# A change to a kernel

A Trainium2 kernel in Tile for eight cores. Each change is traced through the code before it is run; then its result is given, and at the end why.

## The inputs

From the reference program:

~~~python
D_MODEL = 1024
BATCH = 1
SEQ = 1024
DEPTH = 1
EXPAND = 2
D_MIX = EXPAND * D_MODEL
HEAD_DIM = 64
D_SSD = D_MIX // 2
D_SB = D_MIX - D_SSD
N_SSD_HEADS = D_SSD // HEAD_DIM
N_SB_HEADS = D_SB // HEAD_DIM
SSD_GROUPS = 2
SSD_STATE = 128
CONV_WIDTH = 4
D_CONV = D_SSD + 2 * SSD_GROUPS * SSD_STATE
SSD_CHUNK = 128
SB_BLOCK = 128
D_FF = -(-8 * D_MODEL // (3 * 256)) * 256
N_MOD = 6
EPS = 1e-6
IN_SPLITS = [int(s) for s in np.cumsum([D_SSD, D_CONV, N_SSD_HEADS, D_SB, D_SB])]
D_IN_PROJ = IN_SPLITS[-1] + D_SB
kernel_name = "hymba_ssd_stickbreaking_adaln_block"
_drawn_inputs = setup_float32
def setup_float32(seed: int = 0) -> dict:
    key = jax.random.key(0)
    ks = jax.random.split(key, 24)
    f32 = jnp.float32
    nrm = lambda k, shape, s: jax.random.normal(k, shape, f32) * s
    dt0 = jnp.exp(jax.random.uniform(ks[8], (DEPTH, N_SSD_HEADS), f32,
                                     float(np.log(1e-3)), float(np.log(1e-1))))
    dt_bias = dt0 + jnp.log(-jnp.expm1(-dt0))
    return {
        "x": nrm(ks[0], (BATCH, SEQ, D_MODEL), 1.0),
        "c": nrm(ks[1], (BATCH, D_MODEL), 1.0),
        "w_ada": nrm(ks[2], (DEPTH, D_MODEL, N_MOD * D_MODEL), 0.5 * D_MODEL ** -0.5),
        "b_ada": nrm(ks[3], (DEPTH, N_MOD * D_MODEL), 0.01),
        "norm1_w": 1.0 + nrm(ks[4], (DEPTH, D_MODEL), 0.02),
        "w_in": nrm(ks[5], (DEPTH, D_MODEL, D_IN_PROJ), D_MODEL ** -0.5),
        "conv_w": nrm(ks[6], (DEPTH, CONV_WIDTH, D_CONV), CONV_WIDTH ** -0.5),
        "conv_b": nrm(ks[7], (DEPTH, D_CONV), 0.01),
        "dt_bias": dt_bias,
        "a_log": jnp.log(jax.random.uniform(ks[9], (DEPTH, N_SSD_HEADS), f32, 1.0, 16.0)),
        "d_skip": 1.0 + nrm(ks[10], (DEPTH, N_SSD_HEADS), 0.02),
        "ssd_norm_w": 1.0 + nrm(ks[11], (DEPTH, D_SSD), 0.02),
        "q_norm_w": 1.0 + nrm(ks[12], (DEPTH, HEAD_DIM), 0.02),
        "k_norm_w": 1.0 + nrm(ks[13], (DEPTH, HEAD_DIM), 0.02),
        "w_out": nrm(ks[14], (DEPTH, D_MIX, D_MODEL), D_MIX ** -0.5),
        "norm2_w": 1.0 + nrm(ks[15], (DEPTH, D_MODEL), 0.02),
        "w_gate": nrm(ks[16], (DEPTH, D_MODEL, D_FF), D_MODEL ** -0.5),
        "w_up": nrm(ks[17], (DEPTH, D_MODEL, D_FF), D_MODEL ** -0.5),
        "w_down": nrm(ks[18], (DEPTH, D_FF, D_MODEL), D_FF ** -0.5),
    }
def setup_float32(seed=0):
    import zlib
    import numpy as np
    out = dict(_drawn_inputs(seed))
    spreads = {}
    factors = {'b_ada': 4.602,
     'norm1_w': 8.0,
     'conv_b': 47.218,
     'd_skip': 64.0,
     'ssd_norm_w': 24.376,
     'q_norm_w': 8.0,
     'k_norm_w': 8.0,
     'norm2_w': 8.0}
    for name, (base, spread) in spreads.items():
        noise = np.random.default_rng([zlib.crc32(name.encode()), seed]).standard_normal(out[name].shape)
        drawn = base * np.exp(spread * noise) if base else spread * noise
        out[name] = __import__('jax').numpy.asarray(drawn.astype(out[name].dtype))
    for name, factor in factors.items():
        out[name] = (out[name] * factor).astype(out[name].dtype)
    return out
def setup_inputs():
    return {k: jnp.asarray(v).astype(jnp.bfloat16) for k, v in setup_float32(0).items()}
~~~

## The kernel

This version passes the check below.

~~~python
from concourse import mybir
import concourse.bass as bass
import contextlib
F = mybir.dt.float32
B = mybir.dt.bfloat16
A = mybir.ActivationFunctionType
O = mybir.AluOpType
AX = mybir.AxisListType
RG = [list(range(8))]
MESH = ("core_a", "core_b", "hbm")
EPS = 1e-6
def input_shard_spec():
    return {
        "c": (None, MESH),
        "w_ada": (None, MESH, None),
        "dt_bias": (None, MESH),
        "a_log": (None, MESH),
        "d_skip": (None, MESH),
    }
def rev(ap):
    (ps, pn), (s, n) = ap.ap
    return bass.AP(ap.tensor, ap.offset + s * (n - 1), [[ps, pn], [-s, n]])
def kernel(tc, ins, outs):
    nc = tc.nc
    out = outs[0]
    sy, ac, ve, gp, pe = nc.sync, nc.scalar, nc.vector, nc.gpsimd, nc.tensor
    x = ins["x"][0]
    w_in = ins["w_in"][0]
    w_ada = ins["w_ada"][0]
    hs = lambda half: slice(half * 512, (half + 1) * 512)
    NOSYNC = mybir.DependencyInfo(mybir.DependencyClass.NoSync, mybir.DependencyReason.DATA)
    SYNC = mybir.DependencyInfo(mybir.DependencyClass.Sync, mybir.DependencyReason.DATA)
    SETOF = {A.Sigmoid: "sig", A.Softplus: "sp", A.Exp: "exp", A.Silu: "silu"}
    phase = {"set": None, "cur": [], "prev": []}
    def act(dst, src, func, **kw):
        i = ac.activation(dst, src, func, **kw)
        s = SETOF[func]
        if s != phase["set"]:
            phase["set"], phase["prev"], phase["cur"] = s, phase["cur"], []
        for nm in phase["prev"]:
            tc.add_manual_dep(i.ins, nm, NOSYNC, reason="table order")
        phase["cur"].append(i.ins.name)
        return i
    stream = []
    def chunk(dst, src, depth=3):
        i = sy.dma_start(out=dst, in_=src)
        if len(stream) >= depth:
            tc.add_manual_dep(i.ins, stream[-depth], SYNC, reason="paced weight stream")
        stream.append(i.ins.name)
    es = contextlib.ExitStack()
    cst = es.enter_context(tc.sbuf_pool(name="cst", bufs=1))
    frcm = tc.sbuf_pool(name="front", bufs=1, side="right")
    frp = frcm.__enter__()
    early = tc.sbuf_pool(name="early", bufs=1, side="right")
    ea = early.__enter__()
    ident = cst.tile([128, 128], B, name="ident")
    gp.memset(ident[:], 0.0)
    gp.affine_select(out=ident[:], in_=ident[:], pattern=[[1, 128]], compare_op=O.not_equal, fill=1.0,
                     base=0, channel_multiplier=-1)
    mhalf = cst.tile([128, 16], F, name="mhalf")
    gp.memset(mhalf[:], -0.5)
    warm = cst.tile([128, 512], B, name="warm")
    ve.memset(warm[:], 0.0)
    alog = cst.tile([128, 2], B, name="alog")
    cw = cst.tile([128, 1], B, name="c_col")
    sy.dma_start(out=cw[:], in_=ins["c"][0].rearrange("(p o) -> p o", o=1))
    xp = [ea.tile([128, 2, 1024], B, name=f"xp{i}", tag="xp", bufs=4) for i in range(4)]
    xt = [xp[i // 2][:, i % 2, :] for i in range(8)]
    def xload(i):
        return sy.dma_start(out=xp[i][:], in_=x[i * 256:(i + 1) * 256, :].rearrange("(n p) d -> p n d", p=128))
    sy.dma_start(out=alog[:], in_=ins["a_log"][0].partition_broadcast(128))
    xload(0)
    wa1 = ea.tile([128, 2048], B, name="wa1")
    sy.dma_start(out=wa1[:], in_=w_ada[:, 0:2048])
    for i in range(1, 3):
        xload(i)
    pid = nc.sync.partition_id()
    g = pid // 4
    wt = {}
    cols = {"k": 3600 + pid * 128, "q": 2576 + pid * 128, "v": 4624 + pid * 128,
            "x": 1024 + pid * 128, "B": 2048 + g * 128, "C": 2304 + g * 128, "z": pid * 128}
    def wcols(c0, n=128):
        return w_in[:, bass.ds(c0, n)].rearrange("(k p) d -> p k d", p=128)
    def wload(n):
        wt[n] = ea.tile([128, 8, 128], B, name="w_" + n)
        return sy.dma_start(out=wt[n][:], in_=wcols(cols[n]))
    rows = ea.tile([128, 128], B, name="rows")
    ve.memset(rows[:], 0.0)
    rows2 = ea.tile([128, 128], B, name="rows2")
    ve.memset(rows2[:], 0.0)
    r128 = lambda v: v.rearrange("(r p) -> r p", p=128)
    sy.dma_start(out=rows[0:48, :], in_=r128(ins["b_ada"][0]))
    sy.dma_start(out=rows[48:56, :], in_=r128(ins["norm1_w"][0]))
    dtb = cst.tile([128, 2], B, name="dtb")
    dsk = cst.tile([128, 1], B, name="dsk")
    ones = cst.tile([128, 128], B, name="ones")
    ve.memset(ones[:], 1.0)
    U = cst.tile([128, 128], B, name="U")
    gp.affine_select(out=U[:], in_=ones[:], pattern=[[1, 128]], compare_op=O.is_ge, fill=0.0,
                     base=0, channel_multiplier=-1)
    hb = cst.tile([128, 2], B, name="hb")
    ve.memset(hb[:], 0.0)
    ve.memset(hb[0:64, 0:1], 1.0)
    ve.memset(hb[64:128, 1:2], 1.0)
    ps = es.enter_context(tc.psum_pool(name="ps", bufs=1))
    cnt = [0]
    def pt(tag, shape=(128, 512), dt=F, bufs=1):
        cnt[0] += 1
        return ps.tile(list(shape), dt, tag=tag, name=f"{tag}_{cnt[0]}", bufs=bufs)
    mmt = lambda: pt("mm", bufs=2)
    lgt = lambda dt=F: pt("lg", (128, 1024), dt, bufs=2)
    tpt = lambda: pt("tp", (128, 1024), B)
    avt = lambda: pt("av")
    wp = mmt()
    for i in range(15):
        pe.matmul(wp[:], lhsT=warm[:, 0:128], rhs=warm[:], start=True, stop=True)
    cs = cst.tile([128, 1], F, name="cs")
    act(cs[:], cw[:], A.Exp, scale=-1.0)
    ve.tensor_scalar(out=cs[:], in0=cs[:], scalar1=1.0, scalar2=None, op0=O.add)
    ve.reciprocal(cs[:], cs[:])
    aa = cst.tile([128, 2], F, name="aa")
    act(aa[:], alog[:], A.Exp)
    csf = cst.tile([128, 1], F, name="csf")
    ve.tensor_tensor(out=csf[:], in0=cs[:], in1=cw[:], op=O.mult)
    csil = cst.tile([128, 2], B, name="csil")
    ve.tensor_copy(csil[:, 0:1], csf[:])
    ve.tensor_tensor(out=csil[:, 1:2], in0=csf[:], in1=csil[:, 0:1], op=O.subtract)
    def mods(wa, n, nm):
        mp = avt()
        for j in range(n):
            pe.matmul(mp[:, 2 * j:2 * j + 2], lhsT=wa[j // 8][:, (j % 8) * 128:(j % 8 + 1) * 128], rhs=csil[:], start=True, stop=True)
        mine = cst.tile([128, n], F, name="mine" + nm)
        last = ve.tensor_reduce(out=mine[:], in_=mp[:, 0:2 * n].rearrange("p (j t) -> p j t", t=2), axis=AX.X, op=O.add)
        every = cst.tile([128, 8, n], F, name="every" + nm)
        with tc.collective(replica_groups=RG, shared_outs=[every[:]], sems=1) as cc:
            (recv,) = cc.sems
            inc = cc.remote_dma_broadcast_einops(every[:], mine[:], remote_sem=recv, repeat="R p f -> S p R f")
            cc.wait_inc(recv, inc, acquire=[every[:]])
        return last, every
    def modsum(every, n, nm):
        md = cst.tile([128, n], F, name="md" + nm)
        ve.tensor_reduce(out=md[:], in_=every[:].rearrange("p r j -> p j r"), axis=AX.X, op=O.add)
        return md
    ss = cst.tile([128, 8], F, name="ss")
    rs = cst.tile([128, 8], F, name="rs")
    rsh = cst.tile([128, 8], B, name="rsh")
    dg = ea.tile([128, 8, 128], B, name="dg")
    junk = ea.tile([128, 2, 1024], B, name="junk")
    def invsqrt(dst, src, n, scale, eps=EPS):
        ve.tensor_scalar(out=dst, in0=src, scalar1=scale, scalar2=eps, op0=O.mult, op1=O.add)
        gp.tensor_tensor(out=dst, in0=dst, in1=mhalf[:, 0:n], op=O.pow)
    def xnorm(i0, after=None):
        ac.activation(junk[:, 1, :], xt[i0], A.Square, accum_out=ss[:, i0:i0 + 1])
        i = ve.scalar_tensor_tensor(out=junk[:, 0, :], in0=xt[i0 + 1], scalar=1.0, in1=xt[i0 + 1], op0=O.mult,
                                op1=O.mult, accum_out=ss[:, i0 + 1:i0 + 2])
        if after:
            tc.add_manual_dep(i.ins, after.ins.name, NOSYNC, reason="modulation first")
        sl = slice(i0, i0 + 2)
        invsqrt(rs[:, sl], ss[:, sl], 2, 1.0 / 1024)
        for i in (i0, i0 + 1):
            ve.tensor_scalar(out=dg[:, i, :], in0=ident[:], scalar1=rs[:, i:i + 1], scalar2=None, op0=O.mult)
    hT = ea.tile([128, 8, 1024], B, name="hT")
    def xtrans(half):
        l0, l1 = lgt(), lgt()
        m0, m1 = mmt(), mmt()
        t0, v0 = pt("tp"), avt()
        dst = [l0[:, 0:512], l0[:, 512:1024], l1[:, 0:512], l1[:, 512:1024], m0[:], m1[:], t0[:], v0[:]]
        for j in range(4):
            i = half * 4 + j
            for k in range(8):
                pe.matmul(dst[k][:, j * 128:(j + 1) * 128], lhsT=xt[i][:, k * 128:(k + 1) * 128], rhs=dg[:, i, :],
                          start=True, stop=True)
        return dst
    def evac(half, dst):
        for k in (4, 5, 0, 1, 2, 3, 6, 7):
            if k % 2:
                ve.tensor_scalar(out=hT[:, k, hs(half)], in0=dst[k], scalar1=a1[:, k:k + 1], scalar2=sh1[:, k:k + 1],
                                 op0=O.mult, op1=O.add)
            else:
                ac.activation(hT[:, k, hs(half)], dst[k], A.Identity, scale=a1[:, k:k + 1], bias=sh1[:, k:k + 1])
    xnorm(0)
    last, every1 = mods([wa1[:, 0:1024], wa1[:, 1024:2048]], 16, "1")
    i = xload(3)
    tc.add_manual_dep(i.ins, last.ins.name, SYNC, reason="exchange first")
    rp = tpt()
    pe.transpose(rp[:, 0:128], rows[:], ident[:])
    col1 = cst.tile([128, 56], F, name="col1")
    ve.tensor_copy(col1[:], rp[:, 0:56])
    wt["dt"] = ea.tile([128, 8, 2], B, name="w_dt")
    i = sy.dma_start(out=wt["dt"][:], in_=wcols(2560 + pid * 2, 2))
    tc.add_manual_dep(i.ins, last.ins.name, SYNC, reason="exchange first")
    for n in ("k", "q"):
        i = wload(n)
        tc.add_manual_dep(i.ins, last.ins.name, SYNC, reason="exchange first")
    sy.dma_start(out=dtb[:], in_=ins["dt_bias"][0].partition_broadcast(128))
    xnorm(2)
    d0 = xtrans(0)
    xnorm(4)
    md1 = modsum(every1, 16, "1")
    sh1 = cst.tile([128, 8], F, name="sh1")
    a1 = cst.tile([128, 8], F, name="a1")
    ve.tensor_tensor(out=sh1[:], in0=md1[:, 0:8], in1=col1[:, 0:8], op=O.add)
    ve.tensor_tensor(out=a1[:], in0=md1[:, 8:16], in1=col1[:, 8:16], op=O.add)
    a1i = ve.scalar_tensor_tensor(out=a1[:], in0=a1[:], scalar=1.0, in1=col1[:, 48:56], op0=O.add, op1=O.mult)
    xnorm(6, a1i)
    evac(0, d0)
    d1 = xtrans(1)
    evac(1, d1)
    sy.dma_start(out=rows2[56:64, :], in_=r128(ins["norm2_w"][0]))
    sy.dma_start(out=rows2[64:72, :], in_=r128(ins["ssd_norm_w"][0]))
    for h in range(2):
        sy.dma_start(out=rows2[72:73, h * 64:(h + 1) * 64], in_=ins["q_norm_w"][0:1, :])
        sy.dma_start(out=rows2[73:74, h * 64:(h + 1) * 64], in_=ins["k_norm_w"][0:1, :])
    for n in ("v", "x"):
        wload(n)
    ccol = [pid * 128, 1024 + g * 128, 1280 + g * 128]
    for j in range(3):
        sy.dma_start(out=rows2[75 + 4 * j:79 + 4 * j, :], in_=ins["conv_w"][0][:, bass.ds(ccol[j], 128)])
        sy.dma_start(out=rows2[87 + j:88 + j, :], in_=ins["conv_b"][0:1, bass.ds(ccol[j], 128)])
    for h in range(2):
        sy.dma_start(out=dsk[h * 64:(h + 1) * 64, :], in_=ins["d_skip"][0][h:h + 1].partition_broadcast(64))
    for n in ("B", "C", "z"):
        wload(n)
    wa2 = []
    for i in range(2):
        t = ea.tile([128, 2, 1024], B, name=f"wa2_{i}", tag="xp", bufs=4)
        sy.dma_start(out=t[:].rearrange("p a b -> p (a b)"), in_=w_ada[:, 2048 + i * 2048:4096 + i * 2048])
        wa2 += [t[:, 0, :], t[:, 1, :]]
    xown = cst.tile([128, 1024], B, name="xown")
    sy.dma_start(out=xown[:], in_=x[bass.ds(pid * 128, 128), :])
    wo = [cst.tile([128, 4, 1024], B, name=f"wo{i}", tag="wo", bufs=4) for i in range(4)]
    for i in range(4):
        chunk(wo[i][:], ins["w_out"][0].rearrange("(k p) d -> p k d", p=128)[:, 4 * i:4 * i + 4, :], 2)
    mixcm = tc.sbuf_pool(name="mixp", bufs=1)
    mix = mixcm.__enter__()
    smask = mix.tile([128, 1024], B, name="smask")
    gp.memset(smask[:], 0.0)
    gp.affine_select(out=smask[:, 896:1024], in_=smask[:, 896:1024], pattern=[[-1, 128]],
                     compare_op=O.is_gt, fill=1.0, base=0, channel_multiplier=1)
    Ts = [frp.tile([128, 1025], F, name=f"T{i}") for i in range(3)]
    for t in Ts:
        gp.memset(t[:, 1024:1025], 1.0)
    def proj(n, half):
        p = mmt()
        for k in range(8):
            pe.matmul(p[:], lhsT=wt[n][:, k, :], rhs=hT[:, k, hs(half)], start=(k == 0), stop=(k == 7))
        return p
    ET = mybir.EngineType
    fixed = tc.manual_schedule(engines={ET.PE, ET.Activation, ET.DVE})
    fixed.__enter__()
    ce2 = lambda t: t[:].rearrange("p (c e) -> p c e", e=2)
    bc3 = lambda t: t[:].unsqueeze(1).to_broadcast([128, 8, 2])
    dtp = avt()
    for t in range(8):
        for k in range(8):
            pe.matmul(dtp[:, 2 * t:2 * t + 2], lhsT=hT[:, k, t * 128:(t + 1) * 128], rhs=wt["dt"][:, k, :],
                      start=(k == 0), stop=(k == 7))
    dtr = cst.tile([128, 16], F, name="dtr")
    dtv = cst.tile([128, 16], F, name="dtv")
    adt = cst.tile([128, 16], F, name="adt")
    ah = cst.tile([128, 2, 16], B, name="ah")
    ve.tensor_tensor(out=ce2(dtr), in0=dtp[:, 0:16].rearrange("p (c e) -> p c e", e=2), in1=bc3(dtb), op=O.add)
    act(dtv[:], dtr[:], A.Softplus)
    rp = tpt()
    pe.transpose(rp[:, 0:128], rows2[:], ident[:])
    col = cst.tile([128, 128], F, name="col")
    ve.tensor_copy(col[:], rp[:, 0:128])
    qkw = cst.tile([128, 1], F, name="qkw")
    ve.tensor_tensor(out=qkw[:], in0=col[:, 72:73], in1=col[:, 73:74], op=O.mult)
    ve.scalar_tensor_tensor(out=ce2(adt), in0=ce2(dtv), scalar=-1.0, in1=bc3(aa), op0=O.mult, op1=O.mult)
    ve.tensor_copy(ah[:, 0, :], adt[:])
    ve.tensor_tensor(out=ah[:, 1, :], in0=adt[:], in1=ah[:, 0, :], op=O.subtract)
    khat = mix.tile([128, 1024], B, name="khat")
    qraw = mix.tile([128, 1024], B, name="qraw")
    kraw = mix.tile([128, 1024], B, name="kraw", tag="kraw")
    nrq = cst.tile([128, 16], F, name="nrq")
    sqs, rr = {}, {}
    def raw(nm, dst, half):
        p = proj(nm, half)
        ve.tensor_copy(dst[:, hs(half)], p[:])
        sq = mix.tile([128, 512], B, name="sq", tag="sq", bufs=2)
        ve.tensor_tensor(out=sq[:], in0=dst[:, hs(half)], in1=dst[:, hs(half)], op=O.mult)
        sqs[nm, half] = sq
    def sums(nm, half):
        p = avt()
        sq = sqs[nm, half]
        for t in range(4):
            pe.matmul(p[:, 2 * t:2 * t + 2], lhsT=sq[:, t * 128:(t + 1) * 128], rhs=hb[:], start=True, stop=True)
        r = cst.tile([128, 8], F, name=f"r{nm}{half}")
        invsqrt(r[:], p[:, 0:8], 8, 1.0 / 64)
        rr[nm, half] = r
    def kscale(half):
        r = rr["k", half]
        rhl = cst.tile([128, 2, 8], B, name=f"rkhl{half}")
        ve.tensor_copy(rhl[:, 0, :], r[:])
        ve.tensor_tensor(out=rhl[:, 1, :], in0=r[:], in1=rhl[:, 0, :], op=O.subtract)
        p = pt("tp")
        for t in range(4):
            for u in range(2):
                for h in range(2):
                    pe.matmul(p[64 * h:64 * h + 64, t * 128:(t + 1) * 128],
                              lhsT=rhl[:, u, 2 * t + h:2 * t + h + 1].to_broadcast([128, 64]), rhs=ident[:],
                              start=(u == 0), stop=(u == 1))
        ve.scalar_tensor_tensor(out=khat[:, hs(half)], in0=kraw[:, hs(half)], scalar=qkw[:], in1=p[:],
                                op0=O.mult, op1=O.mult)
    def qscale(half):
        ve.tensor_scalar(out=nrq[:, 8 * half:8 * half + 8], in0=rr["q", half][:], scalar1=-0.125, scalar2=None,
                         op0=O.mult)
    nacs = cst.tile([128, 16], F, name="nacs")
    dst_ = cst.tile([128, 16], F, name="dst_")
    dec = cst.tile([128, 16], F, name="dec")
    def cums():
        acp = avt()
        for j, lt in enumerate((U, ones)):
            for t in range(2):
                pe.matmul(acp[:, 16 * j:16 * j + 16], lhsT=lt[:], rhs=ah[:, t, :], start=(t == 0), stop=(t == 1))
        ve.tensor_scalar(out=nacs[:], in0=acp[:, 0:16], scalar1=-1.0, scalar2=None, op0=O.mult)
        ve.tensor_tensor(out=dst_[:], in0=acp[:, 16:32], in1=nacs[:], op=O.add)
        act(dec[:], acp[:, 16:32], A.Exp)
        act(dst_[:], dst_[:], A.Exp)
    E1 = mix.tile([128, 16, 128], B, name="E1")
    Ld = mix.tile([128, 16, 128], B, name="Ld")
    dps = {}
    def decay1(q4):
        p = lgt()
        c4 = slice(q4 * 4, q4 * 4 + 4)
        seg = mix.tile([128, 4, 128], F, name="seg", tag="seg", bufs=2)
        for j in range(4):
            ce = q4 * 4 + j
            for t in range(2):
                pe.matmul(p[:, j * 128:(j + 1) * 128], lhsT=ah[:, t, ce:ce + 1].to_broadcast([128, 128]), rhs=U[:],
                          start=(j == 0 and t == 0), stop=(t == 1), skip_group_check=True)
        act(E1[:, c4, :], p[:, 0:512].rearrange("p (j l) -> p j l", j=4), A.Exp)
        for j in range(4):
            ce = q4 * 4 + j
            ve.tensor_scalar(out=seg[:, j, :], in0=p[:, j * 128:(j + 1) * 128], scalar1=nacs[:, ce:ce + 1], scalar2=0.0,
                             op0=O.add, op1=O.min)
        act(Ld[:, c4, :], seg[:], A.Exp)
        gp.affine_select(out=Ld[:, c4, :], in_=Ld[:, c4, :], pattern=[[0, 4], [1, 128]], compare_op=O.is_ge, fill=0.0,
                         base=0, channel_multiplier=-1)
    diag = mix.tile([128, 12, 128], B, name="diag")
    for j in range(12):
        ac.activation(diag[:, j, :], ident[:], A.Identity, scale=col[:, 75 + j:76 + j])
    vt = mix.tile([128, 8, 128], B, name="vt")
    def vproj(hh):
        p = mmt()
        for t in range(4):
            tt = hh * 4 + t
            for k in range(8):
                pe.matmul(p[:, t * 128:(t + 1) * 128], lhsT=hT[:, k, tt * 128:(tt + 1) * 128], rhs=wt["v"][:, k, :],
                          start=(k == 0), stop=(k == 7))
        ac.copy(vt[:, hh * 4:hh * 4 + 4, :], p[:].rearrange("p (t d) -> p t d", t=4))
    us = {}
    def uproj(n, half):
        if half == 0:
            us[n] = mix.tile([128, 1028], B, name="u" + n, tag="u", bufs=3)
            gp.memset(us[n][:, 0:4], 0.0)
        p = proj(n, half)
        ac.copy(us[n][:, 4 + half * 512:4 + (half + 1) * 512], p[:])
    raw("k", kraw, 0)
    cums()
    raw("k", kraw, 1)
    sums("k", 0)
    raw("q", qraw, 0)
    sums("k", 1)
    decay1(0)
    kscale(0)
    raw("q", qraw, 1)
    sums("q", 0)
    decay1(1)
    kscale(1)
    vproj(0)
    qscale(0)
    sums("q", 1)
    decay1(2)
    decay1(3)
    uproj("x", 0)
    qscale(1)
    def a2a(src, nm):
        dst = cst.tile([128, 8, 128], B, name=nm)
        with tc.collective(replica_groups=RG, shared_outs=[dst[:]], sems=1) as cc:
            (recv,) = cc.sems
            inc = cc.remote_dma_broadcast_einops(dst[:], src[:], remote_sem=recv, rearrange="R p (S f) -> S p R f")
            cc.wait_inc(recv, inc, acquire=[dst[:]])
        return dst
    gm = cst.tile([128, 32], F, name="gm")
    a2 = cst.tile([128, 8], F, name="a2")
    g1, sh2, g2 = gm[:, 0:8], gm[:, 8:16], gm[:, 24:32]
    wgv = ins["w_gate"][0].rearrange("(k p) f -> p k f", p=128)
    wuv = ins["w_up"][0].rearrange("(k p) f -> p k f", p=128)
    wdv = ins["w_down"][0].rearrange("(k p) d -> p k d", p=128)
    groups = [(0, 4), (4, 4), (8, 4), (12, 4), (16, 4), (20, 2)]
    gu = {}
    wd = []
    wdk = lambda k: wd[0][:, k, :] if k < 8 else wd[1][:, k - 8, :]
    def load_gu(pool, i):
        f0, nf = groups[i]
        gu[i] = []
        for nm, v in (("g", wgv), ("u", wuv)):
            t = pool.tile([128, 8, nf * 128], B, name=f"w{nm}{i}")
            for c0 in range(0, nf * 128, 256):
                chunk(t[:, :, c0:c0 + 256], v[:, :, f0 * 128 + c0:f0 * 128 + c0 + 256])
            gu[i].append(t)
    def open_weights():
        wA = es.enter_context(tc.sbuf_pool(name="wA", bufs=1, side="right"))
        for i in range(4):
            load_gu(wA, i)
        wd.append(wA.tile([128, 8, 1024], B, name="wd0"))
        for i in range(0, 8, 2):
            chunk(wd[0][:, i:i + 2, :], wdv[:, i:i + 2, :])
    oT = mix.tile([128, 1024], B, name="oT")
    ws, wTs, ti = {}, {}, [0]
    def front(qb):
        n = (qb + 1) * 128
        zp = [lgt() for _ in range(2)]
        for c0 in range(0, n, 512):
            c1 = min(n, c0 + 512)
            for h in range(2):
                hp = slice(64 * h, 64 * h + 64)
                pe.matmul(zp[h][:, c0:c1], lhsT=qraw[hp, qb * 128:(qb + 1) * 128], rhs=khat[hp, c0:c1],
                          start=True, stop=True)
        for h in range(2):
            sp = frp.tile([128, 1024], F, name="sp", tag="sp", bufs=4)
            T = Ts[ti[0] % 3]
            ti[0] += 1
            w = ws[qb, h] = mix.tile([128, n], B, name=f"w{qb}_{h}")
            o = 1024 - n
            act(sp[:, 0:n], zp[h][:, 0:n], A.Sigmoid, scale=nrq[:, 2 * qb + h:2 * qb + h + 1])
            ve.tensor_tensor_scan(out=rev(T[:, o:1024]), data0=rev(sp[:, 0:n]), data1=rev(smask[:, o:1024]),
                                  initial=1.0, op0=O.mult, op1=O.max)
            gp.tensor_tensor(out=w[:], in0=T[:, o + 1:1025], in1=T[:, o:1024], op=O.subtract)
    def turn(qb, late=True):
        n = (qb + 1) * 128
        if late:
            for h in range(2):
                w = ws[qb, h]
                wT = wTs[qb, h] = mix.tile([128, 1024], B, name="wT", tag="wT", bufs=4)
                tp = lgt(B)
                for kb in range(qb + 1):
                    pe.transpose(tp[:, kb * 128:(kb + 1) * 128], w[:, kb * 128:(kb + 1) * 128], ident[:])
                if h:
                    ve.tensor_copy(wT[:, 0:n], tp[:, 0:n])
                else:
                    ac.copy(wT[:, 0:n], tp[:, 0:n])
            return
        wT = mix.tile([128, 1024], B, name="wT", tag="wT", bufs=4)
        tp = tpt()
        for h in range(2):
            wTs[qb, h] = wT[:, 512 * h:512 * h + n]
            for kb in range(qb + 1):
                pe.transpose(tp[:, 512 * h + kb * 128:512 * h + (kb + 1) * 128], ws[qb, h][:, kb * 128:(kb + 1) * 128],
                             ident[:])
        two = lambda t: t[:].rearrange("p (h n) -> p h n", h=2)[:, :, 0:n]
        ac.copy(two(wT), two(tp))
    def values(qb):
        ap_ = avt()
        for h in range(2):
            for kb in range(qb + 1):
                pe.matmul(ap_[64 * h:64 * h + 64, 0:128], lhsT=vt[:, kb, 64 * h:64 * h + 64],
                          rhs=wTs[qb, h][:, kb * 128:(kb + 1) * 128], start=(kb == 0), stop=(kb == qb))
        ve.tensor_copy(oT[:, qb * 128:(qb + 1) * 128], ap_[:, 0:128])
    conv = {}
    zs = mix.tile([128, 1024], B, name="zs")
    def zproj(half):
        p = proj("z", half)
        ac.copy(zs[:, hs(half)], p[:])
    def convolve(j, half):
        n = "xBC"[j]
        if half == 0:
            conv[n] = mix.tile([128, 1024], B, name="cv" + n)
        p = mmt()
        for t in range(4):
            o = 1 + t + half * 512
            pe.matmul(p[:], lhsT=diag[:, 4 * j + t, :], rhs=us[n][:, o:o + 512], start=(t == 0), stop=(t == 3))
        act(conv[n][:, hs(half)], p[:], A.Silu, bias=col[:, 87 + j:88 + j])
    slot = lambda nm: mix.tile([128, 1028], B, name=nm, tag="u", bufs=3)[:, 0:1024].rearrange("p (c d) -> p c d", c=8)
    flat = lambda t: t.rearrange("p c d -> p (c d)")
    v8 = lambda t: t.rearrange("p (m d) -> p m d", d=64)
    sd = {}
    def natural(hh):
        if hh == 0:
            sd["xdt"], sd["x2"], sd["Bn"] = slot("xdt"), slot("x2"), slot("Bn")
        m8 = slice(hh * 8, hh * 8 + 8)
        tp = pt("mm", (128, 1024), B, bufs=2)
        for c in range(4):
            cc_ = hh * 4 + c
            pe.transpose(tp[:, c * 128:(c + 1) * 128], conv["x"][:, cc_ * 128:(cc_ + 1) * 128], ident[:])
        for c in range(4):
            cc_ = hh * 4 + c
            pe.transpose(tp[:, 512 + c * 128:512 + (c + 1) * 128], conv["B"][:, cc_ * 128:(cc_ + 1) * 128], ident[:])
        bc = lambda t: t[:, m8].unsqueeze(2).to_broadcast([128, 8, 64])
        ve.tensor_tensor(out=v8(flat(sd["xdt"])[:, hs(hh)]), in0=v8(tp[:, 0:512]), in1=bc(dtv), op=O.mult)
        ac.copy(flat(sd["Bn"])[:, hs(hh)], tp[:, 512:1024])
        gp.tensor_tensor(out=v8(flat(sd["x2"])[:, hs(hh)]), in0=v8(flat(sd["xdt"])[:, hs(hh)]), in1=bc(dst_), op=O.mult)
    S = mix.tile([128, 8, 128], F, name="S")
    Sb = mix.tile([128, 8, 128], B, name="Sb")
    gp.memset(S[:, 0, :], 0.0)
    def states(hh):
        p = mmt()
        for j in range(4):
            c = hh * 4 + j
            pe.matmul(p[:, j * 128:(j + 1) * 128], lhsT=sd["Bn"][:, c, :], rhs=sd["x2"][:, c, :], start=True, stop=True)
        for j in range(4):
            c = hh * 4 + j
            if c == 7:
                break
            for e in range(2):
                es_ = slice(64 * e, 64 * e + 64)
                ve.scalar_tensor_tensor(out=S[:, c + 1, es_], in0=S[:, c, es_], scalar=dec[:, 2 * c + e:2 * c + e + 1],
                                        in1=p[:, j * 128 + 64 * e:j * 128 + 64 * e + 64], op0=O.mult, op1=O.add)
        ac.copy(Sb[:, hh * 4:hh * 4 + 4, :], S[:, hh * 4:hh * 4 + 4, :])
    Ld4 = Ld[:].rearrange("p (c e) l -> p c e l", e=2)
    E14 = E1[:].rearrange("p (c e) l -> p c e l", e=2)
    def scores(hh):
        c4 = slice(hh * 4, hh * 4 + 4)
        p = mmt()
        for j in range(4):
            sl = slice((hh * 4 + j) * 128, (hh * 4 + j + 1) * 128)
            pe.matmul(p[:, j * 128:(j + 1) * 128], lhsT=conv["B"][:, sl], rhs=conv["C"][:, sl], start=True, stop=True)
        for e in range(2):
            ve.tensor_tensor(out=Ld4[:, c4, e, :], in0=p[:].rearrange("p (c l) -> p c l", c=4), in1=Ld4[:, c4, e, :],
                             op=O.mult)
    def cdecay():
        CT3 = conv["C"][:].rearrange("p (c l) -> p c l", c=8)
        gp.tensor_tensor(out=E14[:, :, 0, :], in0=CT3, in1=E14[:, :, 0, :], op=O.mult)
        ve.tensor_tensor(out=E14[:, :, 1, :], in0=CT3, in1=E14[:, :, 1, :], op=O.mult)
    def yout(hh):
        if hh == 0:
            sd["yT"] = mix.tile([128, 1024], B, name="yT", tag="kraw")
        yT = sd["yT"]
        p = mmt()
        for j in range(4):
            c = hh * 4 + j
            for e in range(2):
                es_ = slice(64 * e, 64 * e + 64)
                o = p[es_, j * 128:(j + 1) * 128]
                pe.matmul(o, lhsT=sd["xdt"][:, c, es_], rhs=Ld4[:, c, e, :], start=True, stop=False)
                pe.matmul(o, lhsT=Sb[:, c, es_], rhs=E14[:, c, e, :], start=False, stop=True)
        yt0 = mix.tile([128, 512], B, name="yt0", tag="sq", bufs=2)
        ve.scalar_tensor_tensor(out=yt0[:], in0=conv["x"][:, hs(hh)], scalar=dsk[:], in1=p[:], op0=O.mult, op1=O.add)
        ve.tensor_tensor(out=yT[:, hs(hh)], in0=yt0[:], in1=zs[:, hs(hh)], op=O.mult)
    front(3)
    front(2)
    uproj("x", 1)
    front(7)
    vproj(1)
    uproj("B", 0)
    front(6)
    turn(3, False)
    uproj("B", 1)
    uproj("C", 0)
    front(5)
    values(3)
    turn(2, False)
    uproj("C", 1)
    zproj(0)
    front(4)
    values(2)
    zproj(1)
    front(1)
    front(0)
    _, every2 = mods(wa2, 32, "2")
    early.__exit__(None, None, None)
    frcm.__exit__(None, None, None)
    open_weights()
    convolve(0, 0)
    convolve(0, 1)
    turn(7)
    convolve(1, 0)
    convolve(1, 1)
    natural(0)
    values(7)
    natural(1)
    convolve(2, 0)
    convolve(2, 1)
    act(zs[:], zs[:], A.Silu)
    turn(6)
    states(0)
    states(1)
    cdecay()
    scores(0)
    values(6)
    scores(1)
    turn(5)
    yout(0)
    yout(1)
    Y = a2a(sd["yT"], "Yall")
    values(5)
    turn(4)
    turn(1)
    values(4)
    turn(0)
    values(1)
    values(0)
    md2 = modsum(every2, 32, "2")
    ve.tensor_tensor(out=gm[:], in0=md2[:], in1=col1[:, 16:48], op=O.add)
    ve.scalar_tensor_tensor(out=a2[:], in0=gm[:, 16:24], scalar=1.0, in1=col[:, 56:64], op0=O.add, op1=O.mult)
    fixed.__exit__(None, None, None)
    Os = a2a(oT, "Oall")
    def rbcast(r, n, nm):
        rhl = cst.tile([128, 2, n], B, name="hl" + nm)
        ve.tensor_copy(rhl[:, 0, :], r[:])
        ve.tensor_tensor(out=rhl[:, 1, :], in0=r[:], in1=rhl[:, 0, :], op=O.subtract)
        p = avt()
        for j in range(n):
            for u in range(2):
                pe.matmul(p[:, j * 128:(j + 1) * 128], lhsT=rhl[:, u, j:j + 1].to_broadcast([128, 128]), rhs=ident[:],
                          start=(u == 0), stop=(u == 1))
        return p
    ysq = mix.tile([128, 1028], B, name="ysq", tag="u", bufs=3)[:, 0:1024].rearrange("p (c d) -> p c d", c=8)
    gp.tensor_tensor(out=ysq, in0=Y[:], in1=Y[:], op=O.mult)
    gnp = avt()
    for gg in range(2):
        for r in range(4):
            pe.matmul(gnp[:, gg:gg + 1], lhsT=ysq[:, 4 * gg + r, :], rhs=ones[:, 0:1], start=(r == 0), stop=(r == 3))
    gr = cst.tile([128, 2], F, name="gr")
    invsqrt(gr[:], gnp[:, 0:2], 2, 1.0 / 512)
    grb = rbcast(gr, 2, "g")
    Yn = cst.tile([128, 8, 128], B, name="Yn")
    for r in range(8):
        ve.scalar_tensor_tensor(out=Yn[:, r, :], in0=Y[:, r, :], scalar=col[:, 64 + r:65 + r], in1=grb[:, (r // 4) * 128:(r // 4 + 1) * 128],
                                op0=O.mult, op1=O.mult)
    mps = [mmt(), mmt()]
    def out_proj(src, k0, each=None):
        for dd in range(8):
            for k in range(8):
                pe.matmul(mps[dd // 4][:, (dd % 4) * 128:(dd % 4 + 1) * 128],
                          lhsT=wo[(k0 + k) // 4][:, k % 4, dd * 128:(dd + 1) * 128], rhs=src[:, k, :],
                          start=(k0 == 0 and k == 0 and dd % 4 == 0), stop=(k0 == 8 and k == 7), skip_group_check=True)
            if each:
                each(dd)
    out_proj(Yn, 0)
    mixcm.__exit__(None, None, None)
    fin = es.enter_context(tc.sbuf_pool(name="fin", bufs=1))
    xoT = fin.tile([128, 8, 128], B, name="xoT")
    tpx = tpt()
    for k in range(8):
        pe.transpose(tpx[:, k * 128:(k + 1) * 128], xown[:, k * 128:(k + 1) * 128], ident[:])
    ac.copy(xoT[:].rearrange("p k t -> p (k t)"), tpx[:])
    for i in (4, 5):
        load_gu(fin, i)
    wd.append(fin.tile([128, 14, 1024], B, name="wd1"))
    for i in range(0, 14, 2):
        chunk(wd[1][:, i:i + 2, :], wdv[:, 8 + i:10 + i, :])
    x1 = fin.tile([128, 8, 128], F, name="x1")
    x1q = fin.tile([128, 8, 128], B, name="x1q")
    def residual(dd):
        ve.scalar_tensor_tensor(out=x1[:, dd, :], in0=mps[dd // 4][:, (dd % 4) * 128:(dd % 4 + 1) * 128],
                                scalar=g1[:, dd:dd + 1], in1=xoT[:, dd, :], op0=O.mult, op1=O.add)
        ac.activation(x1q[:, dd, :], x1[:, dd, :], A.Square)
    out_proj(Os, 8, residual)
    sp2 = avt()
    for k in range(8):
        pe.matmul(sp2[:, 0:1], lhsT=x1q[:, k, :], rhs=ones[:, 0:1], start=(k == 0), stop=(k == 7))
    r2 = fin.tile([128, 1], F, name="r2")
    invsqrt(r2[:], sp2[:, 0:1], 1, 1.0 / 1024)
    r2b = rbcast(r2, 1, "r2")
    h2 = fin.tile([128, 8, 128], B, name="h2")
    for k in range(8):
        h2f = fin.tile([128, 128], F, name="h2f", tag="h2f", bufs=3)
        ve.scalar_tensor_tensor(out=h2f[:], in0=x1[:, k, :], scalar=a2[:, k:k + 1], in1=r2b[:, 0:128],
                                op0=O.mult, op1=O.mult)
        ac.activation(h2[:, k, :], h2f[:], A.Identity, bias=sh2[:, k:k + 1])
    actT = fin.tile([128, 22, 128], B, name="actT")
    for i, (f0, nf) in enumerate(groups):
        pp = lgt()
        for wgt, o in ((gu[i][0], 0), (gu[i][1], 512)):
            for f in range(nf):
                for k in range(8):
                    pe.matmul(pp[:, o + f * 128:o + (f + 1) * 128], lhsT=wgt[:, k, f * 128:(f + 1) * 128], rhs=h2[:, k, :],
                              start=(k == 0), stop=(k == 7))
        sg = fin.tile([128, 512], F, name="sgl", tag="sgl", bufs=2)
        act(sg[:, 0:nf * 128], pp[:, 0:nf * 128], A.Silu)
        ve.tensor_tensor(out=actT[:, f0:f0 + nf, :].rearrange("p f t -> p (f t)"), in0=pp[:, 512:512 + nf * 128],
                         in1=sg[:, 0:nf * 128], op=O.mult)
    ov = out[0].rearrange("(n p) d -> p n d", p=128)
    for dq in range(4):
        mp = mmt()
        tpo = tpt()
        for d in range(2):
            dd = dq * 2 + d
            for k in range(22):
                pe.matmul(mp[:, d * 128:(d + 1) * 128], lhsT=wdk(k)[:, dd * 128:(dd + 1) * 128], rhs=actT[:, k, :],
                          start=(k == 0), stop=(k == 21))
            x2o = fin.tile([128, 128], B, name="x2o", tag="x2o", bufs=2)
            ve.scalar_tensor_tensor(out=x2o[:], in0=mp[:, d * 128:(d + 1) * 128], scalar=g2[:, dd:dd + 1],
                                    in1=x1[:, dd, :], op0=O.mult, op1=O.add)
            pe.transpose(tpo[:, d * 128:(d + 1) * 128], x2o[:], ident[:])
        res = fin.tile([128, 256], B, name=f"res{dq}")
        ve.tensor_copy(res[:], tpo[:, 0:256])
        ogt = cst.tile([128, 4, 1024], B, name=f"og{dq}", tag="wo", bufs=4)
        og = ogt[:, 0:2, :].rearrange("p a (b f) -> p (a b) f", f=256)
        with tc.collective(replica_groups=RG, shared_outs=[og], sems=1) as cc:
            (recv,) = cc.sems
            inc = cc.remote_dma_broadcast_einops(og, res[:], remote_sem=recv, repeat="R p f -> S p R f")
            cc.wait_inc(recv, inc, acquire=[og])
        sy.dma_start(out=ov[:, :, dq * 256:(dq + 1) * 256], in_=og)
    es.close()
~~~

## The check

Each version is built for the chip and then run in the instruction-level simulator with its race detector on. The run must end, and the outputs must be finite and agree with the reference within bounds. A version can fail by a data race, a semaphore race, a deadlock, NaN or inf, wrong values, a read of memory that it has not written, or a refusal by the build. The simulator fills memory that was never written with NaN and refuses most reads of bytes that still belong to an earlier tile. Tile gives a tile its slot at its first write; tiles of one tag take their slots in the order in which the code first writes them, while other ready work may be reordered; a deadlock over slots is found when the kernel is built. The race detector takes semaphore waits and drains, with what follows from them, as order. Queue order serves between TensorE's matmuls and transposes, except in the row-tile case below; on another engine it does not order a compute instruction's write after an earlier compute instruction's read, whatever the distance. It also counts as data races, when nothing orders them, two engines on one PSUM bank and 32-partition quadrant, reads included; two matmuls from different row tiles of one tiling mode into one bank and quadrant; and two Pool instructions in which different Q7 cores both read or both write the same 16 partitions, the cores being counted from each operand's start partition. A wait on an engine's compute instruction covers its earlier compute instructions. Most reads of SBUF or PSUM bytes last written under another tensor's name are refused, padding included.

## Change 1, to the kernel above

~~~diff
--- before.py
+++ after.py
@@ -98,6 +98,10 @@
     U = cst.tile([128, 128], B, name="U")
     gp.affine_select(out=U[:], in_=ones[:], pattern=[[1, 128]], compare_op=O.is_ge, fill=0.0,
                      base=0, channel_multiplier=-1)
+    mneg = cst.tile([128, 128], B, name="mneg")
+    gp.memset(mneg[:], 0.0)
+    gp.affine_select(out=mneg[:], in_=mneg[:], pattern=[[1, 128]], compare_op=O.is_ge, fill=-1e30,
+                     base=0, channel_multiplier=-1)
     hb = cst.tile([128, 2], B, name="hb")
     ve.memset(hb[:], 0.0)
     ve.memset(hb[0:64, 0:1], 1.0)
@@ -160,24 +164,23 @@
         for i in (i0, i0 + 1):
             ve.tensor_scalar(out=dg[:, i, :], in0=ident[:], scalar1=rs[:, i:i + 1], scalar2=None, op0=O.mult)
     hT = ea.tile([128, 8, 1024], B, name="hT")
-    def xtrans(half):
-        l0, l1 = lgt(), lgt()
-        m0, m1 = mmt(), mmt()
-        t0, v0 = pt("tp"), avt()
-        dst = [l0[:, 0:512], l0[:, 512:1024], l1[:, 0:512], l1[:, 512:1024], m0[:], m1[:], t0[:], v0[:]]
+    def xtrans(half, dst):
         for j in range(4):
             i = half * 4 + j
-            for k in range(8):
+            for k in dst:
                 pe.matmul(dst[k][:, j * 128:(j + 1) * 128], lhsT=xt[i][:, k * 128:(k + 1) * 128], rhs=dg[:, i, :],
                           start=True, stop=True)
-        return dst
     def evac(half, dst):
-        for k in (4, 5, 0, 1, 2, 3, 6, 7):
+        for k in dst:
             if k % 2:
                 ve.tensor_scalar(out=hT[:, k, hs(half)], in0=dst[k], scalar1=a1[:, k:k + 1], scalar2=sh1[:, k:k + 1],
                                  op0=O.mult, op1=O.add)
             else:
                 ac.activation(hT[:, k, hs(half)], dst[k], A.Identity, scale=a1[:, k:k + 1], bias=sh1[:, k:k + 1])
+    def six():
+        l0, l1 = lgt(), lgt()
+        t0, v0 = pt("tp"), avt()
+        return {0: l0[:, 0:512], 1: l0[:, 512:1024], 2: l1[:, 0:512], 3: l1[:, 512:1024], 4: t0[:], 5: v0[:]}
     xnorm(0)
     last, every1 = mods([wa1[:, 0:1024], wa1[:, 1024:2048]], 16, "1")
     i = xload(3)
@@ -194,7 +197,9 @@
         tc.add_manual_dep(i.ins, last.ins.name, SYNC, reason="exchange first")
     sy.dma_start(out=dtb[:], in_=ins["dt_bias"][0].partition_broadcast(128))
     xnorm(2)
-    d0 = xtrans(0)
+    d0 = six()
+    d0[6], d0[7] = mmt()[:], mmt()[:]
+    xtrans(0, d0)
     xnorm(4)
     md1 = modsum(every1, 16, "1")
     sh1 = cst.tile([128, 8], F, name="sh1")
@@ -204,8 +209,6 @@
     a1i = ve.scalar_tensor_tensor(out=a1[:], in0=a1[:], scalar=1.0, in1=col1[:, 48:56], op0=O.add, op1=O.mult)
     xnorm(6, a1i)
     evac(0, d0)
-    d1 = xtrans(1)
-    evac(1, d1)
     sy.dma_start(out=rows2[56:64, :], in_=r128(ins["norm2_w"][0]))
     sy.dma_start(out=rows2[64:72, :], in_=r128(ins["ssd_norm_w"][0]))
     for h in range(2):
@@ -250,26 +253,29 @@
     fixed.__enter__()
     ce2 = lambda t: t[:].rearrange("p (c e) -> p c e", e=2)
     bc3 = lambda t: t[:].unsqueeze(1).to_broadcast([128, 8, 2])
-    dtp = avt()
-    for t in range(8):
-        for k in range(8):
-            pe.matmul(dtp[:, 2 * t:2 * t + 2], lhsT=hT[:, k, t * 128:(t + 1) * 128], rhs=wt["dt"][:, k, :],
-                      start=(k == 0), stop=(k == 7))
     dtr = cst.tile([128, 16], F, name="dtr")
     dtv = cst.tile([128, 16], F, name="dtv")
     adt = cst.tile([128, 16], F, name="adt")
     ah = cst.tile([128, 2, 16], B, name="ah")
-    ve.tensor_tensor(out=ce2(dtr), in0=dtp[:, 0:16].rearrange("p (c e) -> p c e", e=2), in1=bc3(dtb), op=O.add)
-    act(dtv[:], dtr[:], A.Softplus)
-    rp = tpt()
-    pe.transpose(rp[:, 0:128], rows2[:], ident[:])
+    def timestep():
+        dtp = avt()
+        for t in range(8):
+            for k in range(8):
+                pe.matmul(dtp[:, 2 * t:2 * t + 2], lhsT=hT[:, k, t * 128:(t + 1) * 128], rhs=wt["dt"][:, k, :],
+                          start=(k == 0), stop=(k == 7))
+        ve.tensor_tensor(out=ce2(dtr), in0=dtp[:, 0:16].rearrange("p (c e) -> p c e", e=2), in1=bc3(dtb), op=O.add)
+        act(dtv[:], dtr[:], A.Softplus)
+    def adecay():
+        ve.scalar_tensor_tensor(out=ce2(adt), in0=ce2(dtv), scalar=-1.0, in1=bc3(aa), op0=O.mult, op1=O.mult)
+        ve.tensor_copy(ah[:, 0, :], adt[:])
+        ve.tensor_tensor(out=ah[:, 1, :], in0=adt[:], in1=ah[:, 0, :], op=O.subtract)
     col = cst.tile([128, 128], F, name="col")
-    ve.tensor_copy(col[:], rp[:, 0:128])
     qkw = cst.tile([128, 1], F, name="qkw")
-    ve.tensor_tensor(out=qkw[:], in0=col[:, 72:73], in1=col[:, 73:74], op=O.mult)
-    ve.scalar_tensor_tensor(out=ce2(adt), in0=ce2(dtv), scalar=-1.0, in1=bc3(aa), op0=O.mult, op1=O.mult)
-    ve.tensor_copy(ah[:, 0, :], adt[:])
-    ve.tensor_tensor(out=ah[:, 1, :], in0=adt[:], in1=ah[:, 0, :], op=O.subtract)
+    def columns():
+        rp = tpt()
+        pe.transpose(rp[:, 0:128], rows2[:], ident[:])
+        ve.tensor_copy(col[:], rp[:, 0:128])
+        ve.tensor_tensor(out=qkw[:], in0=col[:, 72:73], in1=col[:, 73:74], op=O.mult)
     khat = mix.tile([128, 1024], B, name="khat")
     qraw = mix.tile([128, 1024], B, name="qraw")
     kraw = mix.tile([128, 1024], B, name="kraw", tag="kraw")
@@ -289,11 +295,14 @@
         r = cst.tile([128, 8], F, name=f"r{nm}{half}")
         invsqrt(r[:], p[:, 0:8], 8, 1.0 / 64)
         rr[nm, half] = r
-    def kscale(half):
+    khl = {}
+    def ksplit(half):
         r = rr["k", half]
-        rhl = cst.tile([128, 2, 8], B, name=f"rkhl{half}")
+        rhl = khl[half] = cst.tile([128, 2, 8], B, name=f"rkhl{half}")
         ve.tensor_copy(rhl[:, 0, :], r[:])
         ve.tensor_tensor(out=rhl[:, 1, :], in0=r[:], in1=rhl[:, 0, :], op=O.subtract)
+    def kscale(half):
+        rhl = khl[half]
         p = pt("tp")
         for t in range(4):
             for u in range(2):
@@ -321,26 +330,31 @@
     E1 = mix.tile([128, 16, 128], B, name="E1")
     Ld = mix.tile([128, 16, 128], B, name="Ld")
     dps = {}
-    def decay1(q4):
+    def decays(pair):
         p = lgt()
-        c4 = slice(q4 * 4, q4 * 4 + 4)
-        seg = mix.tile([128, 4, 128], F, name="seg", tag="seg", bufs=2)
-        for j in range(4):
-            ce = q4 * 4 + j
-            for t in range(2):
-                pe.matmul(p[:, j * 128:(j + 1) * 128], lhsT=ah[:, t, ce:ce + 1].to_broadcast([128, 128]), rhs=U[:],
-                          start=(j == 0 and t == 0), stop=(t == 1), skip_group_check=True)
-        act(E1[:, c4, :], p[:, 0:512].rearrange("p (j l) -> p j l", j=4), A.Exp)
-        for j in range(4):
-            ce = q4 * 4 + j
-            ve.tensor_scalar(out=seg[:, j, :], in0=p[:, j * 128:(j + 1) * 128], scalar1=nacs[:, ce:ce + 1], scalar2=0.0,
-                             op0=O.add, op1=O.min)
-        act(Ld[:, c4, :], seg[:], A.Exp)
-        gp.affine_select(out=Ld[:, c4, :], in_=Ld[:, c4, :], pattern=[[0, 4], [1, 128]], compare_op=O.is_ge, fill=0.0,
-                         base=0, channel_multiplier=-1)
+        for q in range(2):
+            q4 = 2 * pair + q
+            for j in range(4):
+                ce = q4 * 4 + j
+                for t in range(2):
+                    pe.matmul(p[:, q * 512 + j * 128:q * 512 + (j + 1) * 128],
+                              lhsT=ah[:, t, ce:ce + 1].to_broadcast([128, 128]), rhs=U[:],
+                              start=(j == 0 and t == 0), stop=(t == 1), skip_group_check=True)
+        c8 = slice(pair * 8, pair * 8 + 8)
+        act(E1[:, c8, :], p[:].rearrange("p (j l) -> p j l", j=8), A.Exp)
+        dps[pair] = p
+    def masked(pair):
+        p = dps[pair]
+        for q in range(2):
+            pe.matmul(p[:, q * 512:(q + 1) * 512], lhsT=ident[:], rhs=mneg[:].unsqueeze(1).to_broadcast([128, 4, 128]),
+                      start=False, stop=True, skip_group_check=True)
+        for j in range(8):
+            ce = pair * 8 + j
+            act(Ld[:, ce, :], p[:, j * 128:(j + 1) * 128], A.Exp, bias=nacs[:, ce:ce + 1])
     diag = mix.tile([128, 12, 128], B, name="diag")
-    for j in range(12):
-        ac.activation(diag[:, j, :], ident[:], A.Identity, scale=col[:, 75 + j:76 + j])
+    def diagonals():
+        for j in range(12):
+            ve.tensor_scalar(out=diag[:, j, :], in0=ident[:], scalar1=col[:, 75 + j:76 + j], scalar2=None, op0=O.mult)
     vt = mix.tile([128, 8, 128], B, name="vt")
     def vproj(hh):
         p = mmt()
@@ -357,24 +371,35 @@
             gp.memset(us[n][:, 0:4], 0.0)
         p = proj(n, half)
         ac.copy(us[n][:, 4 + half * 512:4 + (half + 1) * 512], p[:])
+    d1 = six()
+    xtrans(1, d1)
     raw("k", kraw, 0)
+    evac(1, d1)
+    d1 = {6: pt("tp")[:], 7: avt()[:]}
+    xtrans(1, d1)
+    evac(1, d1)
+    raw("q", qraw, 0)
+    columns()
+    timestep()
+    raw("k", kraw, 1)
+    adecay()
+    sums("k", 0)
+    sums("q", 0)
     cums()
-    raw("k", kraw, 1)
-    sums("k", 0)
-    raw("q", qraw, 0)
+    decays(0)
+    raw("q", qraw, 1)
+    ksplit(0)
     sums("k", 1)
-    decay1(0)
+    masked(0)
+    decays(1)
     kscale(0)
-    raw("q", qraw, 1)
-    sums("q", 0)
-    decay1(1)
-    kscale(1)
-    vproj(0)
     qscale(0)
     sums("q", 1)
-    decay1(2)
-    decay1(3)
-    uproj("x", 0)
+    diagonals()
+    vproj(0)
+    masked(1)
+    ksplit(1)
+    kscale(1)
     qscale(1)
     def a2a(src, nm):
         dst = cst.tile([128, 8, 128], B, name=nm)
@@ -541,6 +566,7 @@
         ve.tensor_tensor(out=yT[:, hs(hh)], in0=yt0[:], in1=zs[:, hs(hh)], op=O.mult)
     front(3)
     front(2)
+    uproj("x", 0)
     uproj("x", 1)
     front(7)
     vproj(1)
~~~

### Trace

1. The diff, hunk by hunk.
- New `mneg` in `cst`: [128,128] bf16, 256 B per partition, written by a Pool memset and an in-place `affine_select`.
- `xtrans` and `evac` take a dict. `six()` takes both `lg` slots (four banks), `tp` and `av`; half 0 adds both `mm` slots.
- Half 1 moves into the manual schedule: keys 0..5, then keys 6,7 in `tp`,`av`.
- `timestep`, `adecay` and `columns` become functions that run later; `kscale` splits into `ksplit` and `kscale`.
- `decay1` becomes `decays(pair)` (one two-bank `lg` tile) plus `masked(pair)`; tag `seg` and a Pool select go.
- `diagonals` moves from ScalarE to VectorE.
- New order of `raw`, `sums`, `cums`, `vproj`; `uproj("x", 0)` goes after `front(2)`.

2. Space. `seg` was 2 x 4 x 128 x 4 = 4096 B in `mix`; `mneg` adds 256 B in `cst`. PSUM: `mm` 2, `lg` 2 x 2, `tp` 1, `av` 1, so eight banks as before. The space shrinks overall.

3. Does `wa2` overwrite `xp` tiles that half 1 still needs? Tag `xp` has four slots. `wa2_0` and `wa2_1` are written, in code order, before `xtrans(1)`, and need two free slots. `xp[0]` and `xp[1]` hold `xt[0..3]`, whose readers are `xnorm(0)`, `xnorm(2)`, `xtrans(0)`; all are earlier. `xt[4..7]` are in `xp[2]`, `xp[3]`, which keep their slots until `xtrans(1)` has read them.

4. Half 1 by hand. `six()` waits for half 0's `lg`, `tp` and `av` evacuations, which `evac(0, d0)` supplies in earlier code. On TensorE: 24 matmuls for keys 0..5, then `raw("k", kraw, 0)` into an `mm` slot freed by `evac(0)`, then 8 matmuls into new `tp` and `av` tiles. Those wait for keys 4 (ScalarE) and 5 (VectorE), which `evac(1, d1)` handles after the VectorE work of `raw k0`; that work needs only a matmul already ahead on TensorE. `for k in dst` iterates keys, parity picks the engine, and all eight k of `hT` half 1 are written before `timestep` and `raw("k", kraw, 1)` read them. `raw q 0` reads half 0 only.

5. Tag `sq`, `bufs=2`. Writes in code order: k0, q0, k1, q1. The third needs k0's slot, whose reader `sums("k", 0)` now stands after `raw("k", kraw, 1)`. Is that a cycle? VectorE stops at k1's square until the matmuls of `sums k0` finish. Those stand on TensorE after `proj(k,1)`, which needs the `mm` slot of k0, released by an earlier VectorE copy. They also need `av`, held by `dtp`, whose reader is the add into `dtr`; on VectorE that add is ahead of k1's square. Nothing TensorE needs lies behind the stopped instruction. The manual schedule names engines, and the printed lines suggest an order within each. An existing case of the same shape is `x2` in `natural(0)`, which takes the slot of `uC` although `convolve(2, ·)` is written later. There the writer is Pool, outside the named engines, so it supports slot reuse against code order without proving this case. q1's square needs `sums q0`, already earlier in code. The dependency graph has no cycle.

6. The other `av` and `tp` users. `av`: key 7, `dtp`, sums k0, sums q0, `acp`, sums k1, sums q1. Each is released by a VectorE or ScalarE read that precedes the next user's needs: sums q0 waits for k0's `tensor_scalar`, behind `adecay`, which waits for Softplus on `dtr`, already available. `tp`: key 6, `columns`, `kscale(0)`, `kscale(1)`. Order holds.

7. The written-bits in `decays`. Each q is one 2 KiB bank (512 fp32). `start` is true only at j=0, t=0 of each q, so that bank's bits clear once. For j=1..3, t=0 finds clear bits and overwrites, t=1 adds; the Trainium skill's PSUM page states this per-column behaviour for matmuls without `first_mm`. At the end all 512 columns are set, so the `masked` matmul with `start=False` adds. Between them ScalarE reads `p` for `E1` before the mask; that read is recorded on the tile, so `masked` waits for it; a synchronised mid-group read is allowed on hardware by the same page, and the matmuls of `decays` carry `skip_group_check=True`.

8. Mask values. `affine_select` keeps 0 where l - p >= 0 and fills -1e30 elsewhere, the region the old select zeroed in `Ld`. `ident.T @ mneg` gives `mneg[p, l]`; products 0 x -1e30 are zero, finite. `Exp` of about -1e30 is 0. Kept entries are acs_l - acs_p, at most rounding above 0, so losing `op1=O.min` costs nothing; -1e30 is finite in bf16.

9. Operands. `rhs=mneg[:].unsqueeze(1).to_broadcast([128, 4, 128])` is 512 moving columns with a zero step, into a 512-column one-bank output. Element counts match; whether the builder wants equal dimension counts is not shown here. `bias=nacs[:, ce:ce+1]` is fp32 [128,1]; ce = 8·pair + j goes 0..15 and matches column j·128. The 1024-wide `E1` read spans two banks like the `front` sigmoid does.

10. Does moving things leave a read before its write? `col` is written in `columns()` before `qkw`, `diagonals`, the convolution bias and `a2`. `ah` comes from `adecay()` before `cums` and `decays`. `nacs` is written in `cums` before `masked(0)`. `ksplit(0)` and `ksplit(1)` follow their `sums`; `qscale(1)` follows `sums("q", 1)`. `khat` halves and `nrq` are ready before `front(3)`. `us["x"]` is made by `uproj("x", 0)` before `uproj("x", 1)`; its `u` slot is still the first.

11. Last neighbours. `lg`: `decays(0)` and `decays(1)` take the two slots; `front(3)` waits for the `Ld` reads. Each `Ld` slice is now written by one ScalarE instruction, and the readers in `scores` depend on it. Table phases stay Softplus, Exp, Sigmoid. `diagonals` on VectorE has the same form as the `dg` scaling.

12. Weighing. The riskiest access is the third `sq` write; it closes because `dtp`'s reader precedes it on VectorE and the `sums k0` matmuls need nothing after it. Next is the mask matmul onto a read bank, closed by the bits set in every column. The 3-D broadcast rhs leaves a small build risk. No fault was found, so the change is expected to pass.

Verdict before the run: it passes the check (chance of passing: 84 in 100).

### Result

The version passed the check.

## Why change 1 passed

A near version produced NaN or inf:

~~~text
concourse.bass_interp.WorkerFailure: Worker process crashed during simulation: 1 (exit code 1), 2 (exit code 1), 3 (exit code 1), 4 (exit code 1), 5 (exit code 1), 6 (exit code 1), 7 (exit code 1), 8 (exit code 1)
Worker 1 raised bass_rust.NonfiniteError: dt.float32@lg_24_545_set:[[1024, 128], [1, 128]]_acted has 6941 nonfinite elements, 42.364501953125%
(The other workers' errors are in this exception's `raised`, and on stderr.)
~~~

From that version to this one:

~~~diff
--- before.py
+++ after.py
@@ -98,4 +98,8 @@
     U = cst.tile([128, 128], B, name="U")
     gp.affine_select(out=U[:], in_=ones[:], pattern=[[1, 128]], compare_op=O.is_ge, fill=0.0,
+                     base=0, channel_multiplier=-1)
+    mneg = cst.tile([128, 128], B, name="mneg")
+    gp.memset(mneg[:], 0.0)
+    gp.affine_select(out=mneg[:], in_=mneg[:], pattern=[[1, 128]], compare_op=O.is_ge, fill=-1e30,
                      base=0, channel_multiplier=-1)
     hb = cst.tile([128, 2], B, name="hb")
@@ -339,9 +343,13 @@
         c8 = slice(pair * 8, pair * 8 + 8)
         act(E1[:, c8, :], p[:].rearrange("p (j l) -> p j l", j=8), A.Exp)
+        dps[pair] = p
+    def masked(pair):
+        p = dps[pair]
+        for q in range(2):
+            pe.matmul(p[:, q * 512:(q + 1) * 512], lhsT=ident[:], rhs=mneg[:].unsqueeze(1).to_broadcast([128, 4, 128]),
+                      start=False, stop=True, skip_group_check=True)
         for j in range(8):
             ce = pair * 8 + j
             act(Ld[:, ce, :], p[:, j * 128:(j + 1) * 128], A.Exp, bias=nacs[:, ce:ce + 1])
-        gp.affine_select(out=Ld[:, c8, :], in_=Ld[:, c8, :], pattern=[[0, 8], [1, 128]], compare_op=O.is_ge, fill=0.0,
-                         base=0, channel_multiplier=-1)
     diag = mix.tile([128, 12, 128], B, name="diag")
     def diagonals():
@@ -383,4 +391,5 @@
     ksplit(0)
     sums("k", 1)
+    masked(0)
     decays(1)
     kscale(0)
@@ -389,4 +398,5 @@
     diagonals()
     vproj(0)
+    masked(1)
     ksplit(1)
     kscale(1)
~~~

The easiest place to break is the exponential over the entries with l < p. `decays` leaves running sums of negative steps in `p`, and adding `nacs` as bias gives acs_l - acs_p: at most about 0 where l >= p, but positive and possibly large where l < p. The old kernel clamped this with `op1=O.min` before `Exp`, then zeroed the region by `affine_select`. The change drops the clamp, so the mask must go in before `Exp`.

`masked` does that. Its matmul adds `mneg` (0 or -1e30) with `start=False`, and every column's written-bit is already set, so it accumulates (PSUM page). `Exp` then gives 0 there. `E1` is read from `p` first, so it stays unmasked.

The near version has no `mneg`. It ran the same `act(Ld[:, ce, :], p[:, j * 128:(j + 1) * 128], A.Exp, bias=nacs[:, ce:ce + 1])` on raw `p` and masked afterwards with `affine_select`. The message reports 6941 nonfinite elements of a 128 by 128 result of an `lg` tile, 42.36%, fewer than the 8128 entries with l < p. Counting the `pt` calls, `lg_24` is the tile that `decays(0)` makes; its `E1` exponential is 1024 columns wide, so a 128-column result is one of the `Ld` exponentials, overflowing where l < p. The later select would have replaced them with 0.0, but the check met the values first. The message decides this rule: nonfinite results of an activation fail, even where a later select would replace them.

On a chip. No chip run of this version is shown, and a pass in the simulator leaves that open.

The trace in hindsight. The forecast was right. Step 8 decided it: the filled region is the one the old select zeroed, `Exp` of about -1e30 is 0, and kept entries are at most rounding above 0, so the lost clamp costs nothing. It did not say that unmasked entries would overflow, and step 12 ranked the `sq` write above this. Step 7 rightly closed accumulation onto set bits and the order of the `E1` read before the mask. The pass settles step 9's doubt on the broadcast `rhs` and step 5's on `sq` order for the builder and simulator. Step 5 also leaned on the manual schedule's ordering, which the printed lines only suggest.

To carry over. When a change drops a clamp before an exponential, check that the masked-out entries are made very negative before `Exp`; a select that zeroes them afterwards does not stop nonfinite values on the way.
